# A change to a kernel

A Trainium2 kernel in raw Bass. Each change is traced through the code before it is run; then its result is given, and at the end why.

## The inputs

From the reference program:

~~~python
D_MODEL = 1024
BATCH = 1
SEQ = 512
DEPTH = 1
D_FF = 2816
A_WIDTH = 512
A_GROUPS = 8
A_GROUP_DIM = A_WIDTH // A_GROUPS
CHUNK = 128
B_HEADS = 8
B_QK_DIM = 64
B_V_DIM = 2 * B_QK_DIM
B_WIDTH = B_HEADS * B_V_DIM
ROPE_THETA = 500000.0
ROT_DIM = B_QK_DIM // 4
Q_BLOCK = 128
NORM_EPS = 1e-6
LN_EPS = 1e-5
COL_SIZES = (D_MODEL, D_MODEL, 2 * A_WIDTH,
             B_HEADS * 2 * B_QK_DIM, B_HEADS * 2 * B_QK_DIM, B_WIDTH)
IN_COLS = sum(COL_SIZES)
COL_SPLITS = tuple(int(c) for c in np.cumsum(COL_SIZES)[:-1])
_first_inputs = first_inputs
_narrow_inputs = first_inputs
D_SSM = 512
SSM_GROUP = 16
N_SSM_GROUPS = D_SSM // SSM_GROUP
SSM_STATE = 64
D_ATTN = D_MODEL - D_SSM
HEAD_DIM = 64
N_Q_HEADS = D_ATTN // HEAD_DIM
N_KV_HEADS = 2
Q_PER_KV = N_Q_HEADS // N_KV_HEADS
KV_DIM = N_KV_HEADS * HEAD_DIM
D_IN = D_SSM + D_ATTN + 2 * KV_DIM
WINDOW = 128
BLOCK = 128
N_BUCKETS = 32
MAX_DISTANCE = 128
CONV_WIDTH = 3
N_MOD = 6
EPS = 1e-6
NEG_INF = -1e30
def setup_inputs(seed=0):
    out = dict(first_inputs(seed))
    for name, value in second_inputs(seed + 1).items():
        if name != "x":
            out[name + "_2"] = value
    return out
def setup_inputs(seed=0):
    import zlib
    import numpy as np
    out = dict(_drawn_inputs(seed))
    spreads = {}
    factors = {'a_ln_gain': 4.415,
     'a_ln_bias': 4.485,
     'b_lambda_q1': 53.12,
     'norm1_w_2': 4.799,
     'lam_re_2': 64.0,
     'lam_im_2': 38.496,
     'log_dt_2': 45.56,
     'ssm_b_re_2': 48.976,
     'ssm_b_im_2': 52.64,
     'ssm_c_re_2': 53.52,
     'ssm_c_im_2': 51.296,
     'b_glu_2': 8.0,
     'q_norm_w_2': 8.0,
     'k_norm_w_2': 8.0,
     'sinks_2': 189.535,
     'out_norm_ssm_2': 6.604,
     'out_norm_attn_2': 6.439,
     'norm2_w_2': 4.353,
     'conv_b_2': 8.0}
    for name, (base, spread) in spreads.items():
        noise = np.random.default_rng([zlib.crc32(name.encode()), seed]).standard_normal(out[name].shape)
        drawn = base * np.exp(spread * noise) if base else spread * noise
        out[name] = jnp.asarray(drawn.astype(out[name].dtype))
    for name, factor in factors.items():
        out[name] = (out[name] * factor).astype(out[name].dtype)
    return out
~~~

## The kernel

This version passes the check below. Parts that the changes do not touch are left out, as marked.

~~~python
import itertools
import math
from contextlib import ExitStack
import numpy as np
import concourse.bass as bass
from concourse import mybir
F32 = mybir.dt.float32
F32R = mybir.dt.float32r
BF16 = mybir.dt.bfloat16
I32 = mybir.dt.int32
ALU = mybir.AluOpType
ACT = mybir.ActivationFunctionType
AX = mybir.AxisListType
P = 128
T = 512
TB = T // P
D = 1024
KD = D // P
FF = 2816
KF = FF // P
# ... lines 21 to 23 left out
QK = 64
# ... lines 25 to 28 left out
NS = 16
SG = 16
WIN = 128
NQ = 8
NKV = 2
# ... lines 34 to 36 left out
PC = 256
# ... lines 38 to 42 left out
MOD_SLOTS = 4
MOD_STEPS = KD + 2
CHUNK = 8
NC = T // CHUNK
NPOW = CHUNK + 1
QUAD = NS // 4
# ... lines 49 to 53 left out
MOD_AT = {"ffn1": 0, "ffn2": BESIDE_STEPS}
# ... lines 55 to 73 left out
ROWS = {}
# ... lines 75 to 93 left out
def build(nc, inp, rel_onehot, out):
    def col_major(w):
        return w.rearrange("l (k p) n -> p (l k) n", p=P)
    rot_dram = nc.dram_tensor("rotations", (P, 2, NS * NC), F32).ap()
    wb_dram = nc.dram_tensor("chunk_inputs", (P, NS, 2, 2, P // 2), F32).ap()
# ... lines 99 to 102 left out
    with ExitStack() as ctx:
# ... lines 104 to 106 left out
        def S(name):
            if name not in sems:
                sems[name] = ctx.enter_context(nc.semaphore(name))
            return sems[name]
        B = [ctx.enter_context(nc.psum_tensor(f"bank{i}", [P, T], F32)) for i in range(8)]
# ... lines 112 to 115 left out
        tmp = sb("tmp", [P, 6, T])
        rstd = sb("rstd", [P, T])
        ident = sb("ident", [P, P])
# ... lines 119 to 123 left out
        stat = sb("stat", [P, 96])
# ... lines 125 to 136 left out
        def col(name, i):
            t, a, _ = ROWS[name]
# ... lines 139 to 142 left out
        def col_at(name, i, off=0):
            t, a, _ = ROWS[name]
# ... lines 145 to 154 left out
        h_hi, h_lo, tz, ca_out = overlay(
# ... lines 156 to 176 left out
        vg, u_g, ya_hi, ya_lo, qT, kT, vtok, ga, gb, aT, m_hi, m_lo, yb_hi, yb_lo, ln_g, ln_b, wsT, ws_in, bs, qk_raw0, qk_raw1 = overlay(
# ... lines 178 to 182 left out
            (4, "gb", [P, KD, T], F32), (0, "aT", [P, 2, T], F32),
            (12, "m_hi", [P, KD, T], F32R), (36, "m_lo", [P, KD, T], F32R), (20, "yb_hi", [P, KD, T], F32R), (28, "yb_lo", [P, KD, T], F32R),
            (12, "ln_g", [P, A_W], F32), (13, "ln_b", [P, A_W], F32),
            (28, "wsT", [P, A_G, P], F32), (30, "ws_in", [P, A_G, P], F32), (32, "bs", [P, 4, P], F32),
            (36, "qk_raw0", [P, TB, T], F32), (40, "qk_raw1", [P, TB, T], F32),
        )
        qk_raw = [qk_raw0, qk_raw1]
        (u2t, scan_t, ys, q2T, k2T, v2, wb, state, gate, uc, oc, rotc, yat, bias, q_sq, k_sq, pT, prob,
         z_hi, z_lo, yat_sq) = overlay(
            2 * KF,
            (0, "u2t", [P, NS, 2, TB, SG], F32), (0, "scan_t", [P, 4, NS // 2, NC], F32), (0, "ys", [P, 4, T], F32),
            (4, "q2T", [P, 4, T], F32), (8, "k2T", [P, NKV, T], F32), (10, "v2", [P, TB, NKV, 2, QK], F32),
            (12, "wb", [P, NS, 2, 2, P // 2], F32), (16, "state", [P, 2, NS, NC], F32), (16, "gate", [P, 4, T], F32),
            (20, "uc", [P, NS, 2, NC], F32), (20, "oc", [P, 4, T], F32), (24, "rotc", [P, 2, NS, NC], F32),
            (28, "yat", [P, 4, T], F32), (40, "bias", [P, NQ, 2 * P], F32),
            (4, "q_sq", [P, TB, T], F32), (8, "k_sq", [P, TB, NKV * QK], F32),
            (32, "pT", [P, 2, 2, T], F32), (36, "prob", [P, 2, 4, 2 * P], F32),
            (12, "z_hi", [P, 4, T], F32R), (24, "z_lo", [P, 4, T], F32R), (4, "yat_sq", [P, 4, T], F32),
        )
        pw = powers[:, 0:2 * NS * NPOW].rearrange("p (w s d) -> p w s d", w=2, s=NS)
        mags = powers[:, 2 * NS * NPOW:3 * NS * NPOW].rearrange("p (s d) -> p s d", s=NS)
        rot_t = powers[:, 3 * NS * NPOW:3 * NS * NPOW + NPOW + NC]
        pw_back = powers_back[:, 0:2 * NS * CHUNK].rearrange("p (w s d) -> p w s d", w=2, s=NS)
        skip = powers_back[:, 2 * NS * CHUNK:].rearrange("p (s h) -> p s h", s=NS)
# ... lines 207 to 218 stand in the diff
            return B[5 if name == "ps" else 7]
        def sw_cols(first, u):
            return stat[:, first + 4 * (u % 2):first + 4 * (u % 2) + 4]
        sb("shared_area", [P, 2 * KF * T])
        def used(n, quarters=4):
            return 4 * n + quarters
        def panel(buf, n, k, c):
            return buf[n % 2][:, :k * c].rearrange("p (k c) -> p k c", k=k)
        X_OF = {"start": ("x_turned", 1), "ffn1": ("ffn1_x", 5), "mixer": ("mixer_x", 1), "ffn2": ("ffn2_x", 5),
                "mix2": ("mix2_x", 1), "ffn3": ("ffn3_x", 5)}
        NORM_PARTS = {"n1": (KD, KD), "nm": (KD, 2), "n2": (KD, 2), "p1": (KD, 2), "ps": (4, 4), "pa": (4, 4), "p2": (KD, 2)}
        NORMS = list(NORM_PARTS)
        NORM, NORM_SQ, NORM_SUM = {}, {}, {}
# ... lines 232 to 241 left out
        def wait_x(eng, stage, k):
            name, first = X_OF[stage]
            eng.wait_ge(S(name), first + k)
# ... lines 245 to 251 left out
            return B[t % 4]
        MIX = BASE["mixer"]
        MIX2 = BASE["mix2"]
# ... lines 255 to 261 stand in the diff
        BEFORE = {name: (part[0], part[3]) for name, part in BEFORE.items()}
        W_IN_COL = {"v_gm": 2 * D + A_W, "qk0": 2 * D + 2 * A_W, "qk1": 2 * D + 2 * A_W + T, "qk2": 3 * D + 2 * A_W,
                    "qk3": 3 * D + 2 * A_W + T, "v0": 4 * D + 2 * A_W, "v1": 4 * D + 2 * A_W + T}
# ... lines 265 to 280 left out
        def o_of(h):
            return qT[:, h, :].rearrange("p (b n) -> p b n", b=TB)
        eps_col, half_pi_col, ln_eps_col = (small[:, i:i + 1] for i in (20, 21, 22))
        eps_width_col = {T: EPS * T, D: EPS * D}
        q2_raw = tmp[:, 0:4, :]
        k2_raw = tmp[:, 4, :].rearrange("p (b n) -> p b n", b=TB)
        def load_row(eng, name):
            tile, at, n = ROWS[name]
            param, _, tap = name.partition(":")
            source = inp[param][0, int(tap)] if tap else (inp[param][0] if inp[param].shape[0] == 1 else inp[param])
            if len(source.shape) == 1:
# ... lines 292 to 297 left out
            eng.dma_start(rows[at:at + n, tile, :], source).then_inc(S("rows_landed"), 16)
        block = ctx.enter_context(nc.Block())
        @block.sync
        def _(sp):
            def load(n, source, k, c):
                if isinstance(n, int):
                    if n >= 2:
                        sp.wait_ge(S("w_split"), n - 1)
# ... lines 306 to 326 left out
            def load_ffn(name, gate, up, gate_col, up_col, down):
                base = BASE[name]
                gate_v, up_v, down_v = col_major(gate), col_major(up), col_major(down)
                first = 0
                if base == 0:
                    load(0, gate_v[:, :, gate_col:gate_col + PC], KD, PC)
                    load(1, up_v[:, :, up_col:up_col + PC], KD, PC)
                    first = 1
# ... lines 335 to 344 left out
            def load_tokens(name, w, at):
                base = PART[name][0]
                for half in range(2):
                    load(base + half, w[:, 4 * half:4 * half + 4, at:at + T], 4, T)
            def load_features(name, w, at, first=0, end=None):
                base, panels, _ = PART[name]
                for i in range(first, end or panels):
                    load(base + i, w[:, :, at + i * PC:at + (i + 1) * PC], KD, PC)
            x_v = inp["x"].rearrange("o (b p) d -> p (o b) d", p=P)
            for q in range(D // PC):
                sp.dma_start(x_in[:, :, q * PC:(q + 1) * PC], x_v[:, :, q * PC:(q + 1) * PC]).then_inc(S(f"x_landed{q}"), 16)
            load_ffn("ffn1", inp["ffn1_w_gate"], inp["ffn1_w_up"], 0, 0, inp["ffn1_w_down"])
            w_in = col_major(inp["w_in"])
# ... lines 358 to 362 left out
            for i in range(2):
                load(PART["a_proj"][0] + i, col_major(inp["a_w_proj"])[:, :, i * T:(i + 1) * T], 4, T)
            load_features("g_b", w_in, D)
            load_features("b_proj", col_major(inp["b_w_proj"]), 0)
# ... lines 367 to 386 stand in the diff
                for half in range(2):
                    sp.wait_ge(S(f"out_turned{half}"), b + 1)
                sp.dma_start(out_v[:, b, :], x_in[:, b, :]).then_inc(S("out_stored"), 16)
            sp.wait_ge(S("out_stored"), 16 * TB)
        @block.gpsimd
        def _(pool):
# ... lines 393 to 405 left out
            def beside(name, behind=None):
                first = MOD_AT[name]
                groups = sum(end - start for start, end, mods, _ in PHASES[name] if mods)
                with pool.Fori(0, groups) as i:
                    for k in range(KD):
                        pool.wait_ge(S("mod_step"), i * MOD_STEPS + (first * MOD_STEPS + k + 1))
                        pool.dma_start(mod_raw[:, k % MOD_SLOTS, :], wm[:, k, bass.ds(i * T + first * T, T)])\
                            .then_inc(S(f"mod_landed{k % MOD_SLOTS}"), 16)
                    if behind:
                        behind(i)
            def split(n):
                pool.wait_ge(S("w_hi_done"), n + 1)
                s = n % 2
                pool.tensor_tensor(w_lo[s][:], w_raw[s][:], w_hi[s][:].bitcast(F32), ALU.subtract).then_inc(S("w_split"), 1)
# ... lines 420 to 429 left out
            def norm(name, before):
                tiles, direct = NORM_PARTS[name]
                for k in range(tiles - direct):
                    wait_x(pool, before, k)
                    done(pool.tensor_tensor(tmp[:, min(k, 1), :], x[:, k, :], x[:, k, :], ALU.mult))
                    if k:
                        ins = pool.tensor_tensor(tmp[:, 0, :], tmp[:, 0, :], tmp[:, 1, :], ALU.add)
# ... lines 437 to 470 left out
            for t in range(2):
                for a in range(CHUNK):
                    late, b = divmod(a, TB)
# ... lines 474 to 481 left out
        def _(act):
# ... lines 483 to 495 left out
            def norm_squares(name, tiles, ready, between={}):
                count, direct = NORM_PARTS[name]
                for d in range(direct):
                    if d in between:
                        split(between[d])
                    ready(act, count - direct + d)
                    if d >= 2:
                        act.wait_ge(S("norm_summed"), NORM_SUM[name] + d - 1)
                    act.activation(tmp[:, 2 + d % 2, :], tiles[:, count - direct + d, :], ACT.Square).then_inc(S("norm_sq"), 1)
            def norm_root(name, width=D):
                act.wait_ge(S("norm_summed"), sums_of(name))
                act.activation(rstd[:], sum_bank(name)[:], ACT.Abs_reciprocal_sqrt, scale=1.0 / width, bias=eps_col).then_inc(S("norm_root"), 1)
# ... lines 508 to 515 left out
            def norm(name, tiles, ready, shift=None, panel=None, between={}):
                norm_squares(name, tiles, ready, between)
                norm_root(name)
                split(panel)
                norm_cast(name, shift=shift)
# ... lines 521 to 599 left out
            def tokens(name, evacuate):
                n = PART[name][0]
                split(n + 2)
                for b in range(TB):
                    if b == TB - 1:
                        split(n + 3)
                    act.wait_ge(S("pe_done"), used(n + 1, b + 1))
                    evacuate(b)
# ... lines 608 to 655 left out
            def beside(u):
                for name, t in beside_done(u):
# ... lines 658 to 661 left out
                    if name != "a_proj":
                        act.wait_ge(S("pe_done"), used(n + i, 2 * per + 2))
                        dst, out = {"g_a": (ga, "g_a_out"), "g_b": (gb, "g_b_out")}[name]
# ... lines 665 to 682 left out
            def o_out(u):
# ... lines 684 to 702 left out
            for h in range(HEADS):
                act.wait_ge(S("yb_h"), h + 1)
                act.copy(yb_hi[:, h, :], tmp[:, h % 4, :]).then_inc(S("yb_hi_out"), 1)
# ... lines 706 to 714 left out
            def m_hi_out(t):
                act.wait_ge(S("m_h"), t + 1)
                act.copy(m_hi[:, t, :], tmp[:, t % 4, :]).then_inc(S("m_hi_out"), 1)
            parts("b_proj", m_hi_out)
            parts("w_out")
            norm("n2", x, lambda eng, k: wait_x(eng, "mixer", k), panel=BASE["ffn2"] + 1)
            swiglu("ffn2")
# ... lines 722 to 763 stand in the diff
                act.wait_ge(S("sw_max"), u + 1)
                for h in range(4):
                    p = prob[:, u % 2, h, lo:]
                    act.activation(p, p, ACT.Exp, bias=sw_cols(48, u)[:, h:h + 1], accum_out=sw_cols(56, u)[:, h:h + 1]).then_inc(S("sw_exp"), 1)
                act.activation(sw_cols(64, u), sw_cols(64, u), ACT.Exp).then_inc(S("sw_exp"), 1)
            def sw_turned(u):
                if u >= 2:
                    act.wait_ge(S("sw_pv"), u - 1)
                for i, kb in enumerate(SW_BLOCKS[u]):
                    act.wait_ge(S("sw_t"), SW_BEFORE[u] + i + 1)
                    act.copy(pT[:, u % 2, kb, :], B[2 * (u % 2) + kb][:]).then_inc(S("sw_t_out"), 1)
            def sw_out(u):
                b, n = SW_UNITS[u]
                act.wait_ge(S("sw_pv"), u + 1)
                o = B[7][:].rearrange("p (j two q) -> p j two q", j=2, two=2)
                for half in range(2):
                    rows_of = slice(64 * half, 64 * half + 64)
                    act.copy(yat[rows_of, 2 * n:2 * n + 2, b * P:(b + 1) * P], o[rows_of, :, half, :]).then_inc(S("sw_out"), 1)
            def s5_gelu(tiles):
                for t in tiles:
                    act.wait_ge(S("y_t"), t + 1)
                    act.activation(ys[:, t, :].rearrange("p (c t) -> p t c", t=CHUNK), turned_bank(t)[:].rearrange("p (t c) -> p t c", t=CHUNK),
                                   ACT.Gelu_apprx_tanh).then_inc(S("z_out"), 1)
                for t in tiles:
                    act.wait_ge(S("z_out"), t + 1)
                    act.copy(z_hi[:, t, :], ys[:, t, :]).then_inc(S("z_hi_out"), 1)
            def gates(tiles):
# ... lines 791 to 817 stand in the diff
                act.activation(yat_sq[:, k, :], yat[:, k, :], ACT.Square).then_inc(S("yat_squared"), 1)
            norm_cast("ps", h_hi[:, 0:4])
            norm_root("pa", T)
            norm_cast("pa", h_hi[:, 4:8])
# ... lines 822 to 824 left out
            norm("p2", x, lambda eng, k: wait_x(eng, "mix2", k), panel=BASE["ffn3"] + 1, shift=lambda k: mod[:, 24 + k:25 + k])
            base = BASE["ffn3"]
            with act.Fori(0, GU_STEPS) as i:
                for half in range(2):
                    split(i * 2 + (base + 2 + half), base + half)
                    for t in range(2):
                        act.wait_ge(S("pe_done"), i * 8 + (4 * base + 4 * half + 2 * t + 2))
                        act.wait_ge(S("hid"), i * 2 + (HID["ffn3"] + t + 1))
                        act.activation(tmp[:, 2 * half + t, :], B[2 * half + t][:], ACT.Identity,
                                       scale=col_at("conv_w_2:2", i * 2, KF * half + t),
                                       bias=col_at("conv_b_2", i * 2, KF * half + t)).then_inc(S("ffn3_own"), 1)
# ... lines 836 to 846 left out
        def _(dve):
            done = Steps(dve, S("dve_done"))
            def split(n, i=None):
# ... lines 850 to 857 left out
                dve.tensor_tensor(w_lo[s][:], w_raw[s][:], w_hi[s][:].bitcast(F32), ALU.subtract).then_inc(S("w_split"), 1)
            def norm(name, tiles, gain, shift=None, hi=None, lo=None, width=D, panel=None):
                hi, lo = (h_hi, h_lo) if hi is None else (hi, lo)
                count, at = NORM_PARTS[name][0], NORM[name]
# ... lines 862 to 867 left out
                for k in range(count + 1):
# ... lines 869 to 875 left out
                    if k:
                        dve.wait_ge(S("norm_hi"), at + k)
                        h, hi_k = tmp[:, 2 + (k - 1) % 4, :], hi[:, k - 1, :].bitcast(F32)
                        if shift is None:
                            ins = dve.tensor_tensor(lo[:, k - 1, :], h, hi_k, ALU.subtract)
                        else:
                            ins = dve.scalar_tensor_tensor(lo[:, k - 1, :], h, shift(k - 1), hi_k, ALU.add, ALU.subtract)
# ... lines 883 to 1271 left out
            n, panels, _ = PART["b_proj"]
# ... lines 1273 to 1285 left out
            n, panels, _ = PART["w_out"]
            for i in range(panels):
                for t in range(2 * i, 2 * i + 2):
                    dve.wait_ge(S("pe_done"), used(n + i, 2 * (t % 2) + 2))
# ... lines 1290 to 1294 left out
            down("ffn2", lambda k: 0.5)
            dve.wait_ge(S("mod_made"), 2)
            for i, name in enumerate(("norm1_w_2", "norm2_w_2")):
# ... lines 1298 to 1318 stand in the diff
                dve.wait_ge(S("scan_in"), 4 * half + 2)
                done(dve.tensor_tensor(t[0], t[0], t[1], ALU.add))
                dve.wait_ge(S("scan_in"), 4 * half + 4)
# ... lines 1322 to 1327 left out
                for part, (first, second, op) in enumerate(((cosine, sine, ALU.subtract), (sine, cosine, ALU.add))):
                    done(dve.tensor_tensor(t[0], t[1], first, ALU.mult))
                    done(dve.tensor_tensor(t[2], t[3], second, ALU.mult))
# ... lines 1331 to 1356 stand in the diff
                p = prob[:, u % 2]
                if u == 0:
                    dve.wait_ge(S("bias_landed"), 16)
                if u >= 2:
                    dve.wait_ge(S("sw_t"), SW_BEFORE[u - 1])
                for odd in range(2):
                    first = 4 * n + odd
                    dve.wait_ge(S("sw_s"), 2 * u + odd + 1)
                    dve.tensor_tensor(p[:, odd:odd + 3:2, lo:], B[2 * (u % 2) + odd][:].rearrange("p (h k) -> p h k", h=2)[:, :, lo:],
                                      bias[:, first:first + 3:2, lo:], ALU.add).then_inc(S("sw_read"), 1)
# ... lines 1367 to 1371 left out
                dve.tensor_scalar(sw_cols(48, u), sw_cols(72, u), -1.0, None, ALU.mult).then_inc(S("sw_max"), 1)
            def sw_scale(u):
                lo = P if SW_UNITS[u][0] == 0 else 0
                p = prob[:, u % 2, :, lo:]
                dve.wait_ge(S("sw_exp"), 5 * (u + 1))
# ... lines 1377 to 1406 stand in the diff
            n, panels, _ = PART["w_out2"]
            for i in range(panels):
                for t in range(2 * i, 2 * i + 2):
                    dve.wait_ge(S("pe_done"), used(n + i, 2 * (t % 2) + 2))
# ... lines 1411 to 1438 left out
        def _(pe):
# ... lines 1440 to 1453 left out
            def chunk_steps(h, b):
                return h[:, b::TB]
            def token_terms(n, k, c, b, hi, lo, k0=0, own=block_of):
                wh, wl = panel(w_hi, n, k, c), panel(w_lo, n, k, c)
                for i in range(k):
                    yield own(hi[:, k0 + i], b), wh[:, i, :]
                    yield own(hi[:, k0 + i], b), wl[:, i, :]
                    yield own(lo[:, k0 + i], b), wh[:, i, :]
            def stream(out_ap, terms, total, first=True, last=True):
                for i, (stationary, moving) in enumerate(terms):
                    mm = pe.matmul(out_ap, stationary, moving, start=first and i == 0, stop=last and i == total - 1)
                return mm
            def norm(name, only=None):
# ... lines 1467 to 1686 left out
            def beside(count):
                for _ in itertools.islice(tiles, count):
                    pass
# ... lines 1690 to 1740 left out
            for i in range(2):
                pe.wait_ge(S("w_split"), n + i + 1)
# ... lines 1743 to 1745 left out
            norm("n2")
            gate_up("ffn2", "n2", silu_free("ffn2"))
# ... lines 1748 to 1816 stand in the diff
                    for odd in range(2):
                        half = slice(64 * odd, 64 * odd + 64)
                        mm = pe.matmul(B[2 * (u % 2) + odd][:, slot * 2 * P + lo:(slot + 1) * 2 * P], q2T[half, 2 * n + slot, b * P:(b + 1) * P],
                                       k2T[half, n, (b - 1) * P + lo:(b + 1) * P], start=True, stop=True)
                        if slot:
                            mm.then_inc(S("sw_s"), 1)
            def sw_turn(u):
                pe.wait_ge(S("sw_p"), u + 1)
                for kb in SW_BLOCKS[u]:
                    for h in range(4):
                        mm = pe.transpose(B[2 * (u % 2) + kb][:, h * P:(h + 1) * P], prob[:, u % 2, h, kb * P:(kb + 1) * P], ident[:])
                    mm.then_inc(S("sw_t"), 1)
            def sw_values(u):
                b, n = SW_UNITS[u]
# ... lines 1831 to 1843 stand in the diff
                    for late in range(2):
                        for t in range(2):
                            own = slice(64 * t, 64 * t + 64)
                            pe.matmul(chunk_bank(q)[own, j * P:(j + 1) * P], uc[own, QUAD * q + j, late, :], tz[own, QUAD * q + j, late, :],
                                      start=j == 0 and late == 0, stop=False)
            def from_states(q):
                pe.wait_ge(S("ca_landed"), 16)
                pe.wait_ge(S("scan_out"), 2 * (q // 2) + 2)
                for j in range(4):
                    for part in range(2):
                        for t in range(2):
                            own = slice(64 * t, 64 * t + 64)
                            mm = pe.matmul(chunk_bank(q)[own, j * P:(j + 1) * P], state[own, part, QUAD * q + j, :], ca_out[own, QUAD * q + j, part, :],
# ... lines 1857 to 1863 stand in the diff
                    for t in range(2):
                        own = slice(64 * t, 64 * t + 64)
                        mm = pe.matmul(turned_bank(q)[own, a * NC:(a + 1) * NC],
# ... lines 1867 to 1869 left out
            def glu(t):
                n = PART["glu"][0]
                if t == 0:
                    pe.wait_ge(S("w_split"), n + 1)
                    pe.wait_ge(S("z_split"), 4)
                    pe.wait_ge(S("z_out"), 4)
# ... lines 1876 to 1910 stand in the diff
            for part, ks in enumerate(((0, 1, 2, 3), (4, 5, 6, 7))):
                for i in range(2):
                    pe.wait_ge(S("w_split"), n + i + 1)
                    by_k(n + i, [out2_bank(2 * i), out2_bank(2 * i + 1)], h_hi, h_lo,
                         lambda k: pe.wait_ge(S("norm_split"), NORM["pa"] + k - 3 if k >= 4 else NORM["ps"] + k + 1), ks)
# ... lines 1916 to 1961 left out
~~~

## The check

Each version is built for the chip and then run in the instruction-level simulator with its race detector on. The run must end, and the outputs must be finite and agree with the reference within bounds. A version can fail by a data race, a semaphore race, a deadlock, NaN or inf, wrong values, a read of memory that it has not written, or a refusal by the build. The simulator fills memory that was never written with NaN and refuses most reads of bytes that still belong to an earlier tile.

## Change 1, to the kernel above

~~~diff
--- before.py
+++ after.py
@@ -207,12 +207,18 @@
         SW_UNITS = [(b, n) for b in range(TB) for n in range(NKV)]
         SW_BLOCKS = [(1,) if b == 0 else (0, 1) for b, _ in SW_UNITS]
         SW_BEFORE = [sum(len(k) for k in SW_BLOCKS[:u]) for u in range(len(SW_UNITS) + 1)]
+        def u2_bank(b):
+            return B[(4, 5, 6, 4)[b]]
+        def u_bank(q):
+            return B[(5, 6, 4, 5)[q]]
+        def input_bank(half, part):
+            return B[((6, 4), (5, 6))[half][part]]
         def chunk_bank(q):
-            return B[4 + q % 2]
+            return B[(4, 7, 4, 7)[q]]
         def turned_bank(q):
-            return B[(6, 4, 5, 6)[q]]
+            return B[(5, 6, 4, 5)[q]]
         def glu_bank(t):
-            return B[(4, 5, 6, 4)[t]]
+            return B[(6, 4, 5, 6)[t]]
         def out2_bank(t):
             return B[(4, 6, 5, 0, 1, 2, 3, 4)[t]]
         def sum_bank(name):
@@ -255,7 +261,7 @@
         MIX_PARTS = (("v_gm", 0, 2, 4), ("u_gm", 2, 2, 4), ("qk0", 4, 2, 4), ("qk1", 6, 2, 4), ("qk2", 8, 2, 4),
                      ("v0", 10, 2, 4), ("qk3", 12, 2, 4), ("v1", 14, 2, 4), ("g_a", 16, 4, 8), ("a_proj", 20, 2, 8),
                      ("g_b", 22, 4, 8), ("b_proj", 26, 4, 8), ("w_out", 30, 4, 8))
-        MIX2_PARTS = (("u2", 0, 2, 4), ("q2", 2, 2, 4), ("kv2", 4, 1, 4), ("glu", 5, 1, 4), ("w_out2", 6, 4, 8))
+        MIX2_PARTS = (("q2", 0, 2, 4), ("kv2", 2, 1, 4), ("u2", 3, 2, 4), ("glu", 5, 1, 4), ("w_out2", 6, 4, 8))
         PART = {name: (MIX + first, panels, outs) for name, first, panels, outs in MIX_PARTS}
         PART.update({name: (MIX2 + first, panels, outs) for name, first, panels, outs in MIX2_PARTS})
         BEFORE = {b[0]: a for parts in (MIX_PARTS, MIX2_PARTS) for a, b in zip(parts, parts[1:])}
@@ -367,20 +373,18 @@
             load_features("w_out", col_major(inp["w_out"]), 0)
             load_ffn("ffn2", inp["ffn2_w_gate"], inp["ffn2_w_up"], 0, 0, inp["ffn2_w_down"])
             w_in = col_major(inp["w_in_2"])
-            load_tokens("u2", w_in, 0)
+            load_tokens("q2", w_in, T)
             wait_x(sp, "ffn2", KD - 1)
             sp.dma_start(wb[:], wb_dram[:]).then_inc(S("tables_landed"), 16)
             sp.dma_start(rotc[:].rearrange("p w s c -> p w (s c)"), rot_dram[:]).then_inc(S("tables_landed"), 16)
-            load_tokens("q2", w_in, T)
             load(PART["kv2"][0], w_in[:, :, 2 * T:2 * T + PC], KD, PC)
+            load_tokens("u2", w_in, 0)
             load(PART["glu"][0], col_major(inp["w_glu_2"]), 4, T)
-            load_features("w_out2", col_major(inp["w_out_2"]), 0, 0, 2)
-            sp.wait_ge(S("pe_done"), used(PART["kv2"][0]))
+            sp.wait_ge(S("pe_done"), used(PART["u2"][0] + 1))
             sp.wait_ge(S("kernels_stored"), 32 * CHUNK)
             sp.dma_start(tz[:], kernels_dram[:]).then_inc(S("tz_landed"), 16)
             sp.dma_start(ca_out[:], ca_dram[:]).then_inc(S("ca_landed"), 16)
-            load_features("w_out2", col_major(inp["w_out_2"]), 0, 2, 3)
-            load_features("w_out2", col_major(inp["w_out_2"]), 0, 3, 4)
+            load_features("w_out2", col_major(inp["w_out_2"]), 0)
             load_ffn("ffn3", inp["w_up_2"], inp["w_up_2"], 0, FF, inp["w_down_2"])
             out_v = out.rearrange("o (b p) d -> p (o b) d", p=P)
             for b in range(TB):
@@ -722,42 +726,44 @@
             down("ffn2")
             act.wait_ge(S("mod_made"), 2)
             norm("p1", x, lambda eng, k: wait_x(eng, "ffn2", k), panel=BASE["mix2"] + 1, shift=lambda k: mod[:, k:k + 1])
-            n = PART["u2"][0]
-            split(n + 2)
-            for b in range(TB):
-                act.wait_ge(S("pe_done"), used(n + 1, b + 1))
-                for t in range(2):
-                    act.copy(u2t[:, :, t, b, :].rearrange("p (k j) h -> p k j h", k=4),
-                             B[b][:].rearrange("p (k t j h) -> p t k j h", k=4, t=2, j=4)[:, t]).then_inc(S("u2_out"), 1)
-            split(n + 3)
-            for q in (0, 2):
-                act.wait_ge(S("u_t"), q + 1)
-                act.copy(uc[:, QUAD * q:QUAD * q + QUAD].rearrange("p s t c -> p (s t c)"), B[4 + q][:]).then_inc(S("u_even"), 1)
             n = PART["q2"][0]
             split(n + 2)
             for b in range(TB):
                 act.wait_ge(S("pe_done"), used(n + 1, b + 1))
                 act.copy(q2_raw[:, b, :], B[b][:]).then_inc(S("q2_out"), 1)
-            act.wait_ge(S("q2_out"), TB)
-            act.activation(q_sq[:], q2_raw[:], ACT.Square).then_inc(S("qk2_sq"), 1)
-            split(n + 3)
+                act.activation(q_sq[:, b, :], B[b][:], ACT.Square).then_inc(S("q2_out"), 1)
             act.wait_ge(S("qk2_ssq"), 1)
             act.activation(stat[:, 0:32], stat[:, 0:32], ACT.Sqrt, scale=1.0 / QK, bias=eps_col).then_inc(S("qk2_root"), 1)
-            n = PART["kv2"][0]
+            split(n + 3)
             for b in range(TB):
-                act.wait_ge(S("pe_done"), used(n, b + 1))
+                act.wait_ge(S("pe_done"), used(n + 2, b + 1))
                 act.copy(k2_raw[:, b, :], B[b][:, 0:NKV * QK]).then_inc(S("kv2_out"), 1)
                 for twice in range(2):
                     act.copy(v2[:, b, :, twice, :], B[b][:, NKV * QK:2 * NKV * QK].rearrange("p (n d) -> p n d", n=NKV)).then_inc(S("kv2_out"), 1)
             act.wait_ge(S("kv2_out"), 3 * TB)
-            act.activation(k_sq[:], k2_raw[:], ACT.Square).then_inc(S("qk2_sq"), 1)
-            split(n + 2)
+            act.activation(k_sq[:], k2_raw[:], ACT.Square).then_inc(S("k2_sq"), 1)
+            split(n + 4)
             act.wait_ge(S("qk2_ssq"), 2)
             act.activation(stat[:, 32:40], stat[:, 32:40], ACT.Sqrt, scale=1.0 / QK, bias=eps_col).then_inc(S("qk2_root"), 1)
             for f in range(6):
                 act.wait_ge(S("qk2_t"), f + 1)
-                dst = q2T[:, f, :] if f < 4 else k2T[:, f - 4, :]
-                act.copy(dst, B[4 + f % 2][:]).then_inc(S("qk2_t_out"), 1)
+                if f < 4:
+                    act.copy(q2T[:, f, :], B[f][:]).then_inc(S("qk2_t_out"), 1)
+                else:
+                    act.copy(k2T[:, f - 4, :], B[f - 2][:]).then_inc(S("qk2_t_out"), 1)
+            def u2_moved(b):
+                first = PART["u2"][0]
+                act.wait_ge(S("pe_done"), used(first, b + 1) if b < 3 else used(first + 1))
+                for t in range(2):
+                    act.copy(u2t[:, :, t, b, :].rearrange("p (k j) h -> p k j h", k=4),
+                             u2_bank(b)[:].rearrange("p (k t j h) -> p t k j h", k=4, t=2, j=4)[:, t]).then_inc(S("u2_out"), 1)
+            def u_moved(q):
+                act.wait_ge(S("u_t"), q + 1)
+                act.copy(uc[:, QUAD * q:QUAD * q + QUAD].rearrange("p s t c -> p (s t c)"), u_bank(q)[:]).then_inc(S("u_moved"), 1)
+            def chunk_out(q):
+                act.wait_ge(S("o_made"), q + 1)
+                act.copy(oc[:, q, :].rearrange("p (a j h) -> p j a h", a=CHUNK, j=4),
+                         chunk_bank(q)[:].rearrange("p (j a h) -> p j a h", j=4, a=CHUNK)).then_inc(S("o_out"), 1)
             def sw_exp(u):
                 b, n = SW_UNITS[u]
                 lo = P if b == 0 else 0
@@ -791,27 +797,50 @@
                 for t in tiles:
                     act.wait_ge(S("pe_done"), used(PART["glu"][0], t + 1))
                     act.activation(gate[:, t, :], glu_bank(t)[:], ACT.Sigmoid, bias=col("b_glu_2", t)).then_inc(S("glu_gate"), 1)
+            u2_moved(0)
+            u2_moved(1)
             sw_exp(0)
+            u2_moved(2)
             sw_exp(1)
-            for u in range(0, 6, 2):
-                sw_turned(u)
-                sw_turned(u + 1)
-                sw_out(u)
-                sw_out(u + 1)
-                sw_exp(u + 2)
-                sw_exp(u + 3)
-                if u == 2:
-                    act.wait_ge(S("scan_out"), 4)
-                    s5_gelu((0, 1, 2))
-                    s5_gelu((3,))
-                if u == 4:
-                    gates(range(4))
+            sw_turned(0)
+            sw_turned(1)
+            sw_out(0)
+            u2_moved(3)
+            sw_out(1)
+            u_moved(0)
+            sw_exp(2)
+            for q in (1, 2, 3):
+                u_moved(q)
+            sw_exp(3)
+            split(PART["glu"][0])
+            sw_turned(2)
+            sw_turned(3)
+            sw_out(2)
+            sw_out(3)
+            chunk_out(0)
+            chunk_out(1)
+            act.wait_ge(S("scan_out"), 4)
+            s5_gelu((0, 1))
+            chunk_out(2)
+            chunk_out(3)
+            s5_gelu((2, 3))
+            sw_exp(4)
+            sw_exp(5)
+            sw_turned(4)
+            sw_turned(5)
+            gates((0, 1))
+            sw_out(4)
+            gates((2, 3))
+            split(PART["glu"][0] + 1)
+            sw_out(5)
+            sw_exp(6)
+            norm_squares("ps", ys, lambda eng, k: eng.wait_ge(S("glu_out"), k + 1))
+            sw_exp(7)
+            split(PART["glu"][0] + 2)
+            norm_root("ps", T)
             sw_turned(6)
             sw_turned(7)
-            split(PART["glu"][0] + 2)
-            norm_squares("ps", ys, lambda eng, k: eng.wait_ge(S("glu_out"), k + 1))
             sw_out(6)
-            norm_root("ps", T)
             sw_out(7)
             act.wait_ge(S("sw_out"), 2 * len(SW_UNITS))
             for k in range(4):
@@ -1298,21 +1327,14 @@
                 at = 8 + 24 * i
                 done(dve.scalar_tensor_tensor(gain2[:, i, :], mod[:, at:at + 8], 1.0, cols(name), ALU.add, ALU.mult))
             norm("p1", x, lambda k: gain2[:, 0, k:k + 1], lambda k: mod[:, k:k + 1], panel=BASE["mix2"] + 1)
-            n = PART["u2"][0]
-            split(n + 2)
-            split(n + 3)
-            for q in (1, 3):
-                dve.wait_ge(S("u_t"), q + 1)
-                dve.tensor_copy(uc[:, QUAD * q:QUAD * q + QUAD].rearrange("p s t c -> p (s t c)"), B[4 + q][:]).then_inc(S("u_odd"), 1)
             def chunks(half):
-                re, im = (B[4 + 2 * half + part][:].rearrange("p (s c) -> p s c", c=NC) for part in range(2))
+                re, im = (input_bank(half, part)[:].rearrange("p (s c) -> p s c", c=NC) for part in range(2))
                 own = slice(NS // 2 * half, NS // 2 * half + NS // 2)
                 cosine, sine = rotc[:, 0, own], rotc[:, 1, own]
                 t = [scan_t[:, i] for i in range(4)]
                 dve.wait_ge(S("bu"), half + 1)
                 if half == 0:
                     dve.wait_ge(S("tables_landed"), 32)
-                    dve.wait_ge(S("bu"), 2)
                     done(dve.memset(state[:, :, :, 0:1], 0.0))
                 for i, (a, w) in enumerate(((re, cosine), (im, sine), (im, cosine), (re, sine))):
                     dve.tensor_tensor(t[i], a, w, ALU.mult).then_inc(S("scan_in"), 1)
@@ -1331,26 +1353,28 @@
                     ins = dve.tensor_tensor(state[:, part, own, 1:NC], t[0][:, :, 0:NC - 1], t[2][:, :, 0:NC - 1], op)
                     ins.then_inc(S("scan_out"), 1)
                     dve.wait_ge(S("scan_out"), 2 * half + part + 1)
-            chunks(0)
             n = PART["q2"][0]
             split(n + 2)
-            chunks(1)
             q_v = q2_raw[:].rearrange("p b (h d) -> p (b h) d", d=QK)
             k_v = k2_raw[:].rearrange("p b (h d) -> p (b h) d", d=QK)
-            dve.wait_ge(S("qk2_sq"), 1)
-            dve.tensor_reduce(stat[:, 0:32], q_sq[:].rearrange("p b (h d) -> p (b h) d", d=QK), AX.X, ALU.add).then_inc(S("qk2_ssq"), 1)
-            split(n + 3)
+            for b in range(TB):
+                dve.wait_ge(S("q2_out"), 2 * b + 2)
+                ins = dve.tensor_reduce(stat[:, 8 * b:8 * b + 8], q_sq[:, b, :].rearrange("p (h d) -> p h d", d=QK), AX.X, ALU.add)
+                if b < TB - 1:
+                    done(ins)
+            ins.then_inc(S("qk2_ssq"), 1)
             dve.wait_ge(S("qk2_root"), 1)
             done(dve.reciprocal(stat[:, 0:32], stat[:, 0:32]))
             done(dve.tensor_tensor(q_v, q_v, spread(stat[:, 0:32], [P, 32, QK]), ALU.mult))
+            split(n + 3)
             dve.tensor_tensor(q_v, q_v, gains[:, 2:3, :].to_broadcast([P, 32, QK]), ALU.mult).then_inc(S("qk2_made"), 1)
-            dve.wait_ge(S("qk2_sq"), 2)
+            dve.wait_ge(S("k2_sq"), 1)
             dve.tensor_reduce(stat[:, 32:40], k_sq[:].rearrange("p b (h d) -> p (b h) d", d=QK), AX.X, ALU.add).then_inc(S("qk2_ssq"), 1)
+            split(n + 4)
             dve.wait_ge(S("qk2_root"), 2)
             done(dve.reciprocal(stat[:, 32:40], stat[:, 32:40]))
             done(dve.tensor_tensor(k_v, k_v, spread(stat[:, 32:40], [P, 8, QK]), ALU.mult))
             dve.tensor_tensor(k_v, k_v, gains[:, 3:4, :].to_broadcast([P, 8, QK]), ALU.mult).then_inc(S("qk2_made"), 1)
-            split(PART["kv2"][0] + 2)
             def sw_max(u):
                 b, n = SW_UNITS[u]
                 lo = P if b == 0 else 0
@@ -1377,30 +1401,31 @@
                 done(dve.tensor_tensor(sw_cols(80, u), sw_cols(56, u), sw_cols(64, u), ALU.add))
                 done(dve.reciprocal(sw_cols(80, u), sw_cols(80, u)))
                 dve.tensor_tensor(p, p, sw_cols(80, u).unsqueeze(2).to_broadcast([P, 4, 2 * P - lo]), ALU.mult).then_inc(S("sw_p"), 1)
-            def chunk_out(q):
-                dve.wait_ge(S("o_made"), q + 1)
-                dve.tensor_copy(oc[:, q, :].rearrange("p (a j h) -> p j a h", a=CHUNK, j=4),
-                                chunk_bank(q)[:].rearrange("p (j a h) -> p j a h", j=4, a=CHUNK)).then_inc(S("o_out"), 1)
             def z_split(tiles):
                 for t in tiles:
                     dve.wait_ge(S("z_hi_out"), t + 1)
                     dve.tensor_tensor(z_lo[:, t, :], ys[:, t, :], z_hi[:, t, :].bitcast(F32), ALU.subtract).then_inc(S("z_split"), 1)
-            sw_max(0)
-            sw_max(1)
-            for u in range(0, 8, 2):
+            for u in (0, 2):
+                sw_max(u)
+                sw_max(u + 1)
                 sw_scale(u)
                 sw_scale(u + 1)
-                if u == 4:
-                    z_split(range(4))
-                if u < 6:
-                    sw_max(u + 2)
-                    sw_max(u + 3)
-                if u == 0:
-                    for q in range(4):
-                        chunk_out(q)
+            chunks(0)
+            chunks(1)
+            sw_max(4)
+            sw_max(5)
+            split(PART["glu"][0])
+            z_split(range(4))
+            sw_scale(4)
+            sw_scale(5)
+            sw_max(6)
+            sw_max(7)
             for t in range(4):
                 dve.wait_ge(S("glu_gate"), t + 1)
                 dve.tensor_tensor(ys[:, t, :], ys[:, t, :], gate[:, t, :], ALU.mult).then_inc(S("glu_out"), 1)
+            split(PART["glu"][0] + 1)
+            sw_scale(6)
+            sw_scale(7)
             split(PART["glu"][0] + 2)
             norm("ps", ys, lambda k: col("out_norm_ssm_2", k), hi=h_hi[:, 0:4], lo=h_lo[:, 0:4], width=T)
             norm("pa", yat, lambda k: col("out_norm_attn_2", k), hi=h_hi[:, 4:8], lo=h_lo[:, 4:8], width=T)
@@ -1748,69 +1773,72 @@
             down("ffn2")
             pe.wait_ge(S("mod_made"), 2)
             norm("p1")
-            tokens("u2", None, "p1", chunk_steps)
+            tokens("q2", None, "p1")
+            n = PART["kv2"][0]
+            pe.wait_ge(S("w_split"), n + 1)
+            for b in range(TB):
+                pe.wait_ge(S("q2_out"), 2 * b + 2)
+                stream(B[b][:, 0:PC], token_terms(n, KD, PC, b, h_hi, h_lo), 3 * KD).then_inc(S("pe_done"), 1)
+            def u2_products():
+                first = PART["u2"][0]
+                for b, half in ((0, 0), (1, 0), (2, 0), (0, 1), (1, 1), (2, 1), (3, 0), (3, 1)):
+                    if b == 0:
+                        pe.wait_ge(S("w_split"), first + half + 1)
+                    if (b, half) == (3, 0):
+                        pe.wait_ge(S("u2_out"), 2)
+                    for j, (stationary, moving) in enumerate(token_terms(first + half, 4, T, b, h_hi, h_lo, 4 * half, chunk_steps)):
+                        mm = pe.matmul(u2_bank(b)[:], stationary, moving, start=half == 0 and j == 0, stop=half == 1 and j == 11)
+                        if j == 11 and (half or b == 3):
+                            mm.then_inc(S("pe_done"), 4 if (b, half) == (3, 1) else 1)
+                        yield
+            u2 = u2_products()
+            def project(count):
+                for _ in itertools.islice(u2, count):
+                    pass
+            def turned_queries():
+                pe.wait_ge(S("kv2_out"), 3 * TB)
+                pe.wait_ge(S("qk2_made"), 1)
+                for f in range(4):
+                    for b in range(TB):
+                        mm = pe.transpose(B[f][:, b * P:(b + 1) * P], q2_raw[:, b, f * P:(f + 1) * P], ident[:])
+                    mm.then_inc(S("qk2_t"), 1)
+            def turned_keys():
+                pe.wait_ge(S("qk2_made"), 2)
+                for n in range(NKV):
+                    pe.wait_ge(S("qk2_t_out"), n + 3)
+                    for b in range(TB):
+                        head = k2_raw[:, b, n * QK:(n + 1) * QK]
+                        for twice in range(2):
+                            mm = pe.matmul(B[2 + n][twice * QK:(twice + 1) * QK, b * P:(b + 1) * P], head, ident[:], start=True, stop=True)
+                    mm.then_inc(S("qk2_t"), 1)
             def chunk_turn(q):
                 pe.wait_ge(S("u2_out"), 2 * TB)
+                if q == 3:
+                    pe.wait_ge(S("u_moved"), 1)
                 for j in range(4):
                     for half in range(2):
-                        mm = pe.matmul(B[4 + q][:, (2 * j + half) * NC:(2 * j + half + 1) * NC],
+                        mm = pe.matmul(u_bank(q)[:, (2 * j + half) * NC:(2 * j + half + 1) * NC],
                                        u2t[:, QUAD * q + j].rearrange("p t b h -> p (t b h)"), ident[:, half::2], start=True, stop=True)
                 mm.then_inc(S("u_t"), 1)
             def chunk_inputs(half):
                 pe.wait_ge(S("tables_landed"), 32)
-                pe.wait_ge(S("u_even"), half + 1)
-                pe.wait_ge(S("u_odd"), half + 1)
+                pe.wait_ge(S("u_moved"), 3 + half)
+                if half:
+                    pe.wait_ge(S("scan_in"), 4)
                 for s in range(NS // 2):
                     st = NS // 2 * half + s
                     for part in range(2):
                         for late in range(2):
                             for t in range(2):
                                 own = slice(64 * t, 64 * t + 64)
-                                mm = pe.matmul(B[4 + 2 * half + part][own, s * NC:(s + 1) * NC], wb[own, st, part, late, :],
+                                mm = pe.matmul(input_bank(half, part)[own, s * NC:(s + 1) * NC], wb[own, st, part, late, :],
                                                uc[own, st, late, :], start=late == 0, stop=late == 1)
                 mm.then_inc(S("bu"), 1)
-            n = PART["q2"][0]
-            for half in range(2):
-                pe.wait_ge(S("w_split"), n + half + 1)
-                for b in range(TB):
-                    if half == 0:
-                        pe.wait_ge(S("u2_out"), 2 * b + 2)
-                    mm = stream(B[b][:], token_terms(n + half, 4, T, b, h_hi, h_lo, 4 * half), 12, half == 0, half == 1)
-                    if half:
-                        mm.then_inc(S("pe_done"), 1)
-                    elif b == TB - 1:
-                        mm.then_inc(S("pe_done"), 4)
-                    if half == 0 and b == 0:
-                        for q in range(4):
-                            chunk_turn(q)
-                    if half == 0 and b >= 2:
-                        chunk_inputs(b - 2)
-            n = PART["kv2"][0]
-            pe.wait_ge(S("w_split"), n + 1)
-            for b in range(TB):
-                pe.wait_ge(S("q2_out"), b + 1)
-                stream(B[b][:, 0:PC], token_terms(n, KD, PC, b, h_hi, h_lo), 3 * KD).then_inc(S("pe_done"), 1)
-            pe.wait_ge(S("scan_in"), 4)
-            for f in range(6):
-                if f == 0:
-                    pe.wait_ge(S("qk2_made"), 1)
-                if f == 4:
-                    pe.wait_ge(S("qk2_made"), 2)
-                if f >= 2:
-                    pe.wait_ge(S("qk2_t_out"), f - 1)
-                for b in range(TB):
-                    if f < 4:
-                        mm = pe.transpose(B[4 + f % 2][:, b * P:(b + 1) * P], q2_raw[:, b, f * P:(f + 1) * P], ident[:])
-                    else:
-                        head = k2_raw[:, b, (f - 4) * QK:(f - 3) * QK]
-                        for twice in range(2):
-                            mm = pe.matmul(B[4 + f % 2][twice * QK:(twice + 1) * QK, b * P:(b + 1) * P], head, ident[:], start=True, stop=True)
-                mm.then_inc(S("qk2_t"), 1)
-            pe.wait_ge(S("kv2_out"), 3 * TB)
-            pe.wait_ge(S("qk2_t_out"), 6)
             def sw_scores(u):
                 b, n = SW_UNITS[u]
                 lo = P if b == 0 else 0
+                if u == 0:
+                    pe.wait_ge(S("qk2_t_out"), 6)
                 if u >= 2:
                     pe.wait_ge(S("sw_t_out"), SW_BEFORE[u - 1])
                 for slot in range(2):
@@ -1831,13 +1859,16 @@
                 pe.wait_ge(S("sw_t_out"), SW_BEFORE[u + 1])
                 if u:
                     pe.wait_ge(S("sw_out"), 2 * u)
-                else:
-                    pe.wait_ge(S("scan_in"), 8)
+                if u == 4:
+                    pe.wait_ge(S("o_out"), 4)
                 products(B[7][:], [(v2[:, b - 1 + kb, n].rearrange("p w d -> p (w d)"), pT[:, u % 2, kb, :]) for kb in SW_BLOCKS[u]])\
                     .then_inc(S("sw_pv"), 1)
             def within_chunks(q):
-                if q < 2:
+                if q == 0:
                     pe.wait_ge(S("tz_landed"), 16)
+                    pe.wait_ge(S("scan_in"), 4)
+                elif q == 1:
+                    pe.wait_ge(S("sw_out"), 2 * 4)
                 else:
                     pe.wait_ge(S("o_out"), q - 1)
                 for j in range(4):
@@ -1857,7 +1888,9 @@
                                            start=False, stop=j == 3 and part == 1)
                 mm.then_inc(S("o_made"), 1)
             def turn_back(q):
-                pe.wait_ge(S("o_out"), max(q + 1, (0, 3, 4, 0)[q]))
+                pe.wait_ge(S("o_out"), q + 1)
+                if q < 2:
+                    pe.wait_ge(S("scan_in"), 8)
                 if q == 3:
                     pe.wait_ge(S("z_out"), 1)
                 for a in range(CHUNK):
@@ -1876,35 +1909,59 @@
                 if t == 3:
                     pe.wait_ge(S("glu_gate"), 1)
                 stream(glu_bank(t)[:], feature_terms(n, 4, T, t * P, z_hi, z_lo), 12).then_inc(S("pe_done"), 1)
-            def beside(u):
-                if u == 0:
-                    within_chunks(0)
-                    within_chunks(1)
-                    from_states(0)
-                    from_states(1)
-                    for q in (2, 3):
-                        within_chunks(q)
-                        from_states(q)
-                if u == 2:
-                    for q in range(4):
-                        turn_back(q)
-                if u == 4:
-                    for t in range(4):
-                        glu(t)
+            project(24)
+            turned_queries()
+            project(12)
+            turned_keys()
+            project(12)
             sw_scores(0)
             sw_scores(1)
-            for u in range(0, 6, 2):
-                sw_turn(u)
-                sw_turn(u + 1)
-                sw_scores(u + 2)
-                sw_values(u)
-                sw_scores(u + 3)
-                sw_values(u + 1)
-                beside(u)
+            project(30)
+            sw_turn(0)
+            project(6)
+            sw_turn(1)
+            sw_scores(2)
+            sw_values(0)
+            project(6)
+            sw_scores(3)
+            project(6)
+            sw_values(1)
+            for q in range(4):
+                chunk_turn(q)
+            chunk_inputs(0)
+            sw_turn(2)
+            sw_turn(3)
+            sw_scores(4)
+            sw_values(2)
+            chunk_inputs(1)
+            sw_scores(5)
+            sw_values(3)
+            within_chunks(0)
+            within_chunks(1)
+            from_states(0)
+            from_states(1)
+            within_chunks(2)
+            within_chunks(3)
+            turn_back(0)
+            turn_back(1)
+            from_states(2)
+            from_states(3)
+            turn_back(2)
+            turn_back(3)
+            glu(0)
+            sw_turn(4)
+            glu(1)
+            sw_turn(5)
+            sw_scores(6)
+            glu(2)
+            sw_scores(7)
+            sw_values(4)
+            glu(3)
+            sw_values(5)
+            norm("ps")
             sw_turn(6)
             sw_turn(7)
             sw_values(6)
-            norm("ps")
             sw_values(7)
             norm("pa")
             n = PART["w_out2"][0]
~~~

### Trace

Step 1. The diff, hunk by hunk.
- Bank helpers: new `u2_bank` (4,5,6,4), `u_bank` (5,6,4,5), `input_bank` ((6,4),(5,6)). `chunk_bank` becomes 4/7, and `turned_bank` and `glu_bank` are permuted.
- `MIX2_PARTS`: order is now q2 (0,1), kv2 (2), u2 (3,4), glu (5), w_out2 (6..9).
- sync: loads follow that order. tz/ca DMAs wait for `used(PART["u2"][0] + 1)`.
- act: q2/kv2 evacuation and squares come first. `u2_moved`, `u_moved` and `chunk_out` become act functions, with a new emission order. `u_even`/`u_odd` become `u_moved`; `qk2_sq` becomes `k2_sq`.
- dve: uc copies and the `n = PART["u2"][0]` splits go. `chunks` reads `input_bank`, and `dve.wait_ge(S("bu"), 2)` is removed. Per-block q reductions are added. `chunks` moves after `sw_scale(3)`.
- pe: u2 becomes a generator, `chunk_inputs(1)` waits on `scan_in` 4, and a new interleaving is laid out.

Step 2. Bank helpers, u2 generator. Do the three banks hold up? Order is (0,0),(1,0),(2,0),(0,1),(1,1),(2,1),(3,0),(3,1) on banks 4,5,6,4,5,6,4,4. Block 3 reuses bank 4 after `pe.wait_ge(S("u2_out"), 2)`, which is both copies of block 0. Items total 8*12 = 96; `project` counts 24+12+12+30+6+6+6 = 96, so all are issued before `chunk_turn(0)`. `pe_done` increments: 1,1,1 for the second halves of blocks 0..2, 1 for (3,0), 4 for (3,1), sum 8 = two panels. `used(first, b + 1)` for b = 0..2 matches, and `used(first + 1)` is met only by the last. Panel `first` is last read by (3,0), exactly when `used(first)` is reached. The count holds.

Step 3. q2/kv2. `pe.wait_ge(S("q2_out"), 2 * b + 2)`: act raises 2 per block (copy, square), so bank b is free before kv2 writes it. The reductions wait for the same values, the last raises `qk2_ssq`, and earlier ones pass through `done`. q_sq occupies units 4..7, as does q2T. q2T is written only after `qk2_t`, behind `qk2_made` 1, behind the reductions. k_sq (unit 8) against k2T (8,9): k2T follows `qk2_made` 2. Turned queries go to B[0..3] after `kv2_out` 12. Keys reuse B[2], B[3] after `qk2_t_out` 3 and 4, the copies of f = 2 and 3. All ordered.

Step 4. u turn. `u_bank` = 5,6,4,5. All u2 banks were evacuated at `u2_out` 8. q = 3 waits `u_moved` 1, which frees bank 5. `chunk_inputs(0)` writes banks 6 and 4, waiting for `u_moved` 3, so copies of q = 1 (bank 6) and q = 2 (bank 4) are done. uc tiles 0..7 need q = 0,1, present. `chunk_inputs(1)` writes banks 5 and 6, waiting for `u_moved` 4 (bank 5 free) and `scan_in` 4 (bank 6 read). PSUM is clean here.

Step 5. Now `chunks`, with `dve.wait_ge(S("bu"), 2)` gone. What did it protect besides PSUM? The overlay counts in units of T = 512 fp32: `m_hi` at 12 is 8 units up to `yb_hi` at 20, and the area is 2*KF*T. `(12, "wb", [P, NS, 2, 2, P // 2], F32)` holds 16*2*2*64 = 4096 elements, 8 units, so 12..19. `(16, "state", [P, 2, NS, NC], F32)` holds 2*16*64 = 2048 elements, units 16..19. Hence state lies on wb's second half, element 2048 onward, that is wb[st] for st = 8..15 (256 elements each).

Step 6. Who reads those bytes? `chunk_inputs(half)` with half = 1 runs st = 8..15 and reads `wb[own, st, part, late, :]`. Before the change DVE touched state only at `bu` 2, after every one of these reads. Now trace:
- PE: `chunk_inputs(0)` raises `bu` to 1, then goes on to turns, scores and values.
- DVE: waits `bu` 1 and `tables_landed` 32, then `memset(state[:, :, :, 0:1], 0.0)`, then four multiplies raising `scan_in` to 4.
- PE: `chunk_inputs(1)` passes `pe.wait_ge(S("scan_in"), 4)` only after that memset.
The memset zeroes state offsets 0, 64, 128, ..., which are column 0 of each wb[st, part, late] row for st 8..15. It is ordered before the reads, so it corrupts values deterministically: 32 weight columns become zero.

Step 7. The later state writes: `dve.tensor_tensor(state[:, part, own, 1:NC], ...)` in half 0, own = 0..7. Part 0 covers offsets 0..511, wb st 8 and 9; part 1 covers 1024..1535, wb st 12 and 13. DVE reaches them after `scan_in` 2 and 4, its own scan steps and combine products. PE reads st 8..15 in 64 matmuls after `scan_in` 4. Is there an edge from `bu` 2 to these writes? The printed waits on that path are `bu` with half + 1 = 1, `tables_landed`, `scan_in` and `scan_out`. The first wait for `bu` 2 is in `chunks(1)`, after these writes. Lines 1322 to 1327 are left out; no printed line supplies the edge, and the old code had it at the removed line. In the other direction, PE waits on `scan_out` only in `from_states`, after `chunk_inputs(1)`. So the DVE writes and the PE reads of the same SBUF bytes have no order: a data race. The Trainium skill's big-picture page says engines run in parallel and meet only through semaphores.

Step 8. Remaining places. scan_t (units 0..3) over u2t: `bu` 1 comes from a matmul issued behind `chunk_turn(3)`, and matmuls complete in program order, so it is safe. oc over uc: `chunk_out(q)` follows `o_made`, after within_chunks(q), and unit 20+q holds exactly uc's group q. Bank 7: `within_chunks(1)` waits `sw_out` 8 (units 0..3), and `sw_values(4)` waits `o_out` 4. Bank 4 for `within_chunks(0)` waits `scan_in` 4, which covers both reads of input bank 4. `turn_back(0)` and `(1)` on banks 5, 6 wait `scan_in` 8. `glu(3)` on bank 6 waits `glu_gate` 1. The gate over state (16..19) is written after glu, hence after `from_states(3)`.

Step 9. No wait cycle appears in the new order: act's `u_moved` and `sw_exp(2..3)` precede DVE's `chunks`, and PE's `sw_scores(4)` needs only `sw_t_out`. Two faults share one cause: zeroed wb columns (wrong values seen only at the final comparison), and the unordered state writes against wb reads, which a race detector meets during the run. The forecast is therefore a data race on shared_area units 16..19, between DVE's state writes and PE's `chunk_inputs(1)`.

Verdict before the run: it fails with a data race (chance of passing: 4 in 100).

### Result

The version read memory that it had not written, or went out of bounds.

~~~text
RuntimeError: Attempt to read data for sbuf tensor wb (id: 139) accessed memory that's potentially conflicting with
  - state (line 105, 
~~~

## Trying a fix

Step 6 found it: the early `memset` gives bytes of `wb` (id 139) to `state`, and `chunk_inputs(1)` then reads them. The message is cut after "line 105,". A `bu` 2 wait must precede every `state` write, yet follow `scan_in` 4, for which PE waits.

~~~diff
--- before.py
+++ after.py
@@ -1336,7 +1336,9 @@
                 if half == 0:
                     dve.wait_ge(S("tables_landed"), 32)
-                    done(dve.memset(state[:, :, :, 0:1], 0.0))
                 for i, (a, w) in enumerate(((re, cosine), (im, sine), (im, cosine), (re, sine))):
                     dve.tensor_tensor(t[i], a, w, ALU.mult).then_inc(S("scan_in"), 1)
+                if half == 0:
+                    dve.wait_ge(S("bu"), 2)
+                    done(dve.memset(state[:, :, :, 0:1], 0.0))
                 dve.wait_ge(S("scan_in"), 4 * half + 2)
                 done(dve.tensor_tensor(t[0], t[0], t[1], ALU.add))
~~~

The four multiplies write only `scan_t`, so they release bank 6 through `scan_in` 4 before DVE waits for `bu` 2. PE then finishes every read of `wb` ahead of the memset and of the later `state` writes, which also removes the race of step 7. No cycle appears: `sw_scale(3)` precedes `chunks(0)`, and `sw_values(2)` needs only ScalarE. The remaining risk is a fault elsewhere in the large reordering that the early stop hid, likely behind left-out lines. Chance of passing: 73 in 100.

The patched version passed the check.

The pass confirms that `state` taking the bytes of `wb` too early stopped the failing version's run, and that no fault which the patch leaves in place lay behind it in the check; the patched version was not run on a chip. The patch cures the fault and keeps the shared units. It gives up the overlap of the combine steps of `chunks(0)` with `chunk_inputs(1)`; by the printed lines, the `bu` 2 wait and the memset could both stand lower, just ahead of the `state[:, part, own, 1:NC]` writes, if lines 1322 to 1327, which are left out, do not touch `state` (not run).

## Why change 1 failed

The rule is the check's own: it refuses most reads of bytes that have passed to another tile. That the reader was the first matmul of `chunk_inputs(1)` is likely. The earlier kernel was protected by `dve.wait_ge(S("bu"), 2)`, which kept the memset behind both halves. The failing version's result on a chip would be wrong too (not run): by the code, the memset zeroes 32 columns of `wb` before they are multiplied.

The trace in hindsight. Steps 5 and 6 hold and reached the cause. Step 9 went wrong: it ranked the zeroed columns as "wrong values seen only at the final comparison" and put the race first. The stated check "refuses most reads of bytes that still belong to an earlier tile"; step 6 had already shown a read of bytes that another tile had taken, ordered on every schedule by `scan_in` 4. That text, held against step 6's order, would have given the refusal before the run.

Step 7's race, the `state[:, part, own, 1:NC]` writes against reads of st 8, 9, 12 and 13, has no ordering edge in the printed lines, but the message does not report it and no run showed it as a race. In the patched version `bu` 2 orders those reads before the writes, while `state` still shares its units with `wb`.

To carry over. When a change relaxes a wait between a producer and another engine, list every overlay name the released instruction writes and check which names on the same units are still to be read. Where a wait fixes that write before the read, and the read is among those that the check refuses (most reads, not all), forecast the ownership refusal rather than a race or a final mismatch.
